# Layer-b sample phase: the sub-layer norm of the prompt tiles moved one sample earlier and partly split into half tiles

A Trainium2 kernel in raw Bass, reviewed for correctness before it was run.

## The reference

~~~python
import math
import jax, jax.numpy as jnp
from jax import lax
import numpy as np
D_MODEL = 1024
BATCH = 1
SEQ = 512
DEPTH = 2
DEC_BATCH = 8
DEC_SEQ = 16
PAST_LEN = 256
CHUNK = 64
Q_BLOCK = 128
N_A = DEPTH // 2
N_B = DEPTH - N_A
SB_HEADS = 16
SB_HEAD_DIM = D_MODEL // SB_HEADS
SB_WIDTH = SB_HEADS * SB_HEAD_DIM
DA_HEADS = 8
DA_HEAD_DIM = D_MODEL // (2 * DA_HEADS)
DA_V_DIM = 2 * DA_HEAD_DIM
DA_WIDTH = DA_HEADS * DA_V_DIM
DA_QK_WIDTH = DA_HEADS * 2 * DA_HEAD_DIM
ROT_DIM = DA_HEAD_DIM // 4
ROPE_THETA = 500000.0
NORM_EPS = 1e-6
MASK_VALUE = -1e30
kernel_name = "yoco_stickbreak_diffattn_stream_step"
def _rmsnorm(x, g):
    xf = x.astype(jnp.float32)
    y = xf * lax.rsqrt(jnp.mean(xf * xf, axis=-1, keepdims=True) + NORM_EPS)
    return (y * g.astype(jnp.float32)).astype(x.dtype)
def _adaln(c, w, b):
    return jnp.dot(jax.nn.silu(c), w) + b
def _rotary(x, pos):
    half = ROT_DIM // 2
    inv = ROPE_THETA ** (-jnp.arange(0, ROT_DIM, 2, dtype=jnp.float32) / ROT_DIM)
    ang = pos.astype(jnp.float32)[:, None] * inv[None, :]
    cos = jnp.cos(ang)[:, None, None, :]
    sin = jnp.sin(ang)[:, None, None, :]
    xr = x[..., :ROT_DIM].astype(jnp.float32)
    x1, x2 = xr[..., :half], xr[..., half:]
    rot = jnp.concatenate([x1 * cos - x2 * sin, x2 * cos + x1 * sin], axis=-1)
    return jnp.concatenate([rot.astype(x.dtype), x[..., ROT_DIM:]], axis=-1)
def _sweep(fn, q, q_pos):
    b, t = q.shape[0], q.shape[1]
    if t > Q_BLOCK and t % Q_BLOCK == 0:
        n = t // Q_BLOCK
        qb = jnp.moveaxis(q.reshape((b, n, Q_BLOCK) + q.shape[2:]), 1, 0)
        pb = q_pos.reshape(n, Q_BLOCK)
        out = lax.map(lambda a: fn(a[0], a[1]), (qb, pb))
        out = jnp.moveaxis(out, 0, 1)
        return out.reshape((b, t) + out.shape[3:])
    return fn(q, q_pos)
def _sb_block(q, q_pos, k, v, k_pos):
    z = jnp.einsum('bqhd,bkhd->bhqk', q, k, preferred_element_type=jnp.float32) * (SB_HEAD_DIM ** -0.5)
    mask = k_pos[None, :] < q_pos[:, None]
    log_beta = jax.nn.log_sigmoid(z)
    log_stay = jnp.where(mask, jax.nn.log_sigmoid(-z), 0.0)
    later = lax.cumsum(log_stay, axis=3, reverse=True) - log_stay
    a = jnp.where(mask, jnp.exp(log_beta + later), 0.0)
    return jnp.einsum('bhqk,bkhd->bqhd', a, v.astype(jnp.float32)).astype(v.dtype)
def _diff_block(q, q_pos, k, v, k_pos, lam):
    s = jnp.einsum('bqhcd,bkhcd->bhcqk', q, k, preferred_element_type=jnp.float32) * (DA_HEAD_DIM ** -0.5)
    mask = (k_pos[None, :] // CHUNK) <= (q_pos[:, None] // CHUNK)
    s = jnp.where(mask, s, MASK_VALUE)
    p = jax.nn.softmax(s, axis=-1)
    w = p[:, :, 0] - lam * p[:, :, 1]
    return jnp.einsum('bhqk,bkhe->bqhe', w, v.astype(jnp.float32))
def _trunk(x, c, q_pos, k_pos, caches, p):
    b, t, _ = x.shape
    new_ak, new_av = [], []
    for i in range(N_A):
        shift, scale, gate = jnp.split(_adaln(c, p['mod_w_a'][i], p['mod_b_a'][i]), 3, axis=-1)
        h = _rmsnorm(x, p['ln_pre_a'][i]) * (1.0 + scale[:, None, :]) + shift[:, None, :]
        q, k, v, g = jnp.split(jnp.dot(h, p['w_in_a'][i]), 4, axis=-1)
        q = q.reshape(b, t, SB_HEADS, SB_HEAD_DIM)
        k = k.reshape(b, t, SB_HEADS, SB_HEAD_DIM)
        v = v.reshape(b, t, SB_HEADS, SB_HEAD_DIM)
        new_ak.append(k)
        new_av.append(v)
        if caches is None:
            k_all, v_all = k, v
        else:
            k_all = jnp.concatenate([caches[0][i], k], axis=1)
            v_all = jnp.concatenate([caches[1][i], v], axis=1)
        o = _sweep(lambda qb, pb: _sb_block(qb, pb, k_all, v_all, k_pos), q, q_pos)
        y = jnp.dot(o.reshape(b, t, SB_WIDTH) * jax.nn.silu(g), p['w_out_a'][i])
        x = x + gate[:, None, :] * _rmsnorm(y, p['ln_post_a'][i])
    kv_shift, kv_scale = jnp.split(_adaln(c, p['mod_w_kv'], p['mod_b_kv']), 2, axis=-1)
    h = _rmsnorm(x, p['ln_kv']) * (1.0 + kv_scale[:, None, :]) + kv_shift[:, None, :]
    kb, vb = jnp.split(jnp.dot(h, p['w_kv_b']), 2, axis=-1)
    kb = _rotary(kb.reshape(b, t, DA_HEADS, 2, DA_HEAD_DIM), q_pos)
    vb = vb.reshape(b, t, DA_HEADS, DA_V_DIM)
    if caches is None:
        kb_all, vb_all = kb, vb
    else:
        kb_all = jnp.concatenate([caches[2], kb], axis=1)
        vb_all = jnp.concatenate([caches[3], vb], axis=1)
    for j in range(N_B):
        lambda_init = 0.8 - 0.6 * math.exp(-0.3 * (N_A + j))
        shift, scale, gate = jnp.split(_adaln(c, p['mod_w_b'][j], p['mod_b_b'][j]), 3, axis=-1)
        h = _rmsnorm(x, p['ln_pre_b'][j]) * (1.0 + scale[:, None, :]) + shift[:, None, :]
        q, g = jnp.split(jnp.dot(h, p['w_in_b'][j]), [DA_QK_WIDTH], axis=-1)
        q = _rotary(q.reshape(b, t, DA_HEADS, 2, DA_HEAD_DIM), q_pos)
        f32 = jnp.float32
        lam = (jnp.exp(jnp.sum(p['lambda_q1'][j].astype(f32) * p['lambda_k1'][j].astype(f32)))
               - jnp.exp(jnp.sum(p['lambda_q2'][j].astype(f32) * p['lambda_k2'][j].astype(f32)))
               + lambda_init)
        o = _sweep(lambda qb, pb: _diff_block(qb, pb, kb_all, vb_all, k_pos, lam), q, q_pos)
        o = (_rmsnorm(o, p['subln_b'][j]) * (1.0 - lambda_init)).astype(x.dtype)
        y = jnp.dot(o.reshape(b, t, DA_WIDTH) * jax.nn.silu(g), p['w_out_b'][j])
        x = x + gate[:, None, :] * _rmsnorm(y, p['ln_post_b'][j])
    return x, jnp.stack(new_ak, axis=0), jnp.stack(new_av, axis=0), kb, vb
def setup_inputs(seed: int = 0) -> dict:
    key = jax.random.key(seed)
    ks = jax.random.split(key, 32)
    f32 = jnp.float32
    D = D_MODEL
    sd = D ** -0.5
    def nrm(k, shape, s=1.0):
        return jax.random.normal(k, shape, f32) * s
    def gain(k, shape):
        return 1.0 + 0.05 * jax.random.normal(k, shape, f32)
    return {
        "x_prompt": nrm(ks[0], (BATCH, SEQ, D)),
        "x_sample": nrm(ks[1], (DEC_BATCH, DEC_SEQ, D)),
        "c_prompt": nrm(ks[2], (BATCH, D)),
        "c_sample": nrm(ks[3], (DEC_BATCH, D)),
        "cache_a_k": nrm(ks[4], (N_A, DEC_BATCH, PAST_LEN, SB_HEADS, SB_HEAD_DIM)),
        "cache_a_v": nrm(ks[5], (N_A, DEC_BATCH, PAST_LEN, SB_HEADS, SB_HEAD_DIM)),
        "cache_b_k": nrm(ks[6], (DEC_BATCH, PAST_LEN, DA_HEADS, 2, DA_HEAD_DIM)),
        "cache_b_v": nrm(ks[7], (DEC_BATCH, PAST_LEN, DA_HEADS, DA_V_DIM)),
        "ln_pre_a": gain(ks[8], (N_A, D)),
        "ln_post_a": gain(ks[9], (N_A, D)),
        "mod_w_a": nrm(ks[10], (N_A, D, 3 * D), sd),
        "mod_b_a": nrm(ks[11], (N_A, 3 * D), 0.02),
        "w_in_a": nrm(ks[12], (N_A, D, 4 * SB_WIDTH), sd),
        "w_out_a": nrm(ks[13], (N_A, SB_WIDTH, D), SB_WIDTH ** -0.5),
        "ln_kv": gain(ks[14], (D,)),
        "mod_w_kv": nrm(ks[15], (D, 2 * D), sd),
        "mod_b_kv": nrm(ks[16], (2 * D,), 0.02),
        "w_kv_b": nrm(ks[17], (D, DA_QK_WIDTH + DA_WIDTH), sd),
        "ln_pre_b": gain(ks[18], (N_B, D)),
        "ln_post_b": gain(ks[19], (N_B, D)),
        "mod_w_b": nrm(ks[20], (N_B, D, 3 * D), sd),
        "mod_b_b": nrm(ks[21], (N_B, 3 * D), 0.02),
        "w_in_b": nrm(ks[22], (N_B, D, DA_QK_WIDTH + DA_WIDTH), sd),
        "w_out_b": nrm(ks[23], (N_B, DA_WIDTH, D), DA_WIDTH ** -0.5),
        "lambda_q1": nrm(ks[24], (N_B, DA_HEAD_DIM), 0.1),
        "lambda_k1": nrm(ks[25], (N_B, DA_HEAD_DIM), 0.1),
        "lambda_q2": nrm(ks[26], (N_B, DA_HEAD_DIM), 0.1),
        "lambda_k2": nrm(ks[27], (N_B, DA_HEAD_DIM), 0.1),
        "subln_b": gain(ks[28], (N_B, DA_V_DIM)),
    }
def reference(x_prompt, x_sample, c_prompt, c_sample, cache_a_k, cache_a_v, cache_b_k, cache_b_v,
              ln_pre_a, ln_post_a, mod_w_a, mod_b_a, w_in_a, w_out_a,
              ln_kv, mod_w_kv, mod_b_kv, w_kv_b,
              ln_pre_b, ln_post_b, mod_w_b, mod_b_b, w_in_b, w_out_b,
              lambda_q1, lambda_k1, lambda_q2, lambda_k2, subln_b):
    params = {
        'ln_pre_a': ln_pre_a, 'ln_post_a': ln_post_a, 'mod_w_a': mod_w_a, 'mod_b_a': mod_b_a,
        'w_in_a': w_in_a, 'w_out_a': w_out_a,
        'ln_kv': ln_kv, 'mod_w_kv': mod_w_kv, 'mod_b_kv': mod_b_kv, 'w_kv_b': w_kv_b,
        'ln_pre_b': ln_pre_b, 'ln_post_b': ln_post_b, 'mod_w_b': mod_w_b, 'mod_b_b': mod_b_b,
        'w_in_b': w_in_b, 'w_out_b': w_out_b,
        'lambda_q1': lambda_q1, 'lambda_k1': lambda_k1, 'lambda_q2': lambda_q2, 'lambda_k2': lambda_k2,
        'subln_b': subln_b,
    }
    pos_p = jnp.arange(x_prompt.shape[1], dtype=jnp.int32)
    y_prompt, a_k_p, a_v_p, b_k_p, b_v_p = _trunk(x_prompt, c_prompt, pos_p, pos_p, None, params)
    past = cache_b_k.shape[1]
    t_new = x_sample.shape[1]
    q_pos_s = past + jnp.arange(t_new, dtype=jnp.int32)
    k_pos_s = jnp.arange(past + t_new, dtype=jnp.int32)
    y_sample, a_k_s, a_v_s, b_k_s, b_v_s = _trunk(
        x_sample, c_sample, q_pos_s, k_pos_s, (cache_a_k, cache_a_v, cache_b_k, cache_b_v), params)
    return (y_prompt, y_sample, a_k_p, a_v_p, b_k_p, b_v_p, a_k_s, a_v_s, b_k_s, b_v_s)
_drawn_inputs = setup_inputs
def setup_inputs(seed=0):
    import zlib
    import numpy as np
    out = dict(_drawn_inputs(seed))
    spreads = {}
    factors = {'mod_b_kv': 2.701, 'lambda_q1': 5.746, 'lambda_k1': 8.0}
    for name, (base, spread) in spreads.items():
        noise = np.random.default_rng([zlib.crc32(name.encode()), seed]).standard_normal(out[name].shape)
        drawn = base * np.exp(spread * noise) if base else spread * noise
        out[name] = __import__('jax').numpy.asarray(drawn.astype(out[name].dtype))
    for name, factor in factors.items():
        out[name] = (out[name] * factor).astype(out[name].dtype)
    return out
~~~

## The kernel before

This version passed the check below.

Parts that the change does not touch are left out, as marked.

~~~python
import math
from contextlib import ExitStack
import numpy as np
import concourse.bass as bass
from concourse import mybir
from concourse.alu_op_type import AluOpType as ALU
F32 = mybir.dt.float32
BF16 = mybir.dt.bfloat16
F32R = mybir.dt.float32r
ACT = mybir.ActivationFunctionType
AX = mybir.AxisListType
P = 128
D = 1024
KT = D // P
SEQ = 512
NT = SEQ // P
NSEQ = 8
NEW = 16
TT = NT + 1
TOK = TT * P
PAST = 256
PK = PAST // P
KEYS = PAST + NEW
PAIRS = 8
HD = 64
NC = 512
ROWS = 1 + NSEQ
SCALE = HD ** -0.5
EPS = 1e-6
NEG = -1e30
ROT = HD // 4
HALF = ROT // 2
LAMBDA_INIT = 0.8 - 0.6 * math.exp(-0.3)
HEAD = 8
UNITS = [(h, i) for i in (3, 2, 1, 0) for h in (0, 1)]
KB = 256
C_ID, C_SEL, C_EXP, C_EXS, C_COS, C_SIN, C_M0, C_M1 = 0, 128, 137, 265, 393, 433, 473, 474
C_PAIR = 475
C_SE2 = C_PAIR + 2 * P
C_N = C_SE2 + 2 * ROWS
# ... lines 41 to 68 left out
def build(nc, i, o):
    ctx = ExitStack()
    with ctx:
        def sb(name, shape, dt=F32):
            return ctx.enter_context(nc.sbuf_tensor(name, shape, dt))
        def sem(name):
            return ctx.enter_context(nc.semaphore(name))
        with nc.sbuf_tensor("arena_rounded", [P, 141 * KB], F32R) as rounded:
# ... lines 77 to 83 left out
        X, RA, RB, RC, RD, KN = (region(20) for _ in range(6))
        X_r, RA_r = (rounded[:, 20 * KB * n:20 * KB * (n + 1)] for n in range(2))
        WR, RH = region(16), region(5)
# ... lines 87 to 100 left out
        G = [sb(f"gate_{l}", [P, 2, D]) for l in "ab"]
# ... lines 102 to 120 left out
        PIECES = [(0, 1), (1, 2), (2, 4), (4, 6), (6, 8)]
        NF = len(PIECES)
        X_ORDER = [NT] + list(range(NT))
# ... lines 124 to 138 left out
        AT = cut(KN, 0, h=2, j=NT, q=NC)
# ... lines 140 to 157 left out
        WTW = P + NEW
# ... lines 159 to 162 left out
        ps = [ctx.enter_context(nc.psum_tensor(f"bank{b}", [P, NC], F32)) for b in range(8)]
# ... lines 164 to 194 left out
        SL = 4
# ... lines 196 to 223 left out
        BATCHES = SL * YA
# ... lines 225 to 257 left out
        NORM_DVE = [NT] + list(range(NT))
# ... lines 259 to 298 left out
        ALL = [("s", 0), ("s", 1)] + [("p", k) for k in range(KT)]
        MIXED = [("s", 0), ("p", 0), ("p", 1), ("p", 2), ("s", 1), ("p", 3)] + [("p", k) for k in range(4, KT)]
        HALVES = [[("s", 0)] + [("p", k) for k in range(4)], [("p", k) for k in range(4, KT)] + [("s", 1)]]
        OPENING = [("q", 0), ("p", 0), ("q", 1), ("p", 1)]
# ... lines 303 to 306 left out
        STAGES = [("xa", OPENING, (6, 7)), ("qa", ALL, (6,)), ("ka", ALL, (6,)),
# ... lines 308 to 354 left out
        H_BASE = {"xa": 0, "ya": KT, "kv": 2 * KT, "b": 3 * KT, "yb": 4 * KT}
# ... lines 356 to 387 left out
        def _(sp):
# ... lines 389 to 532 left out
            for q in range(2):
                sp.wait_ge(d_out[q], 16 * 4 * NSEQ // 4)
            sp.dma_start(obuf[:, NT, :], o_rows.rearrange("s q n -> (s q) n")).then_inc(s_oin, 16)
            load(SL * YB + 2)
            load(SL * YB + 3)
# ... lines 538 to 596 left out
        def _(act):
# ... lines 598 to 608 left out
            def x_root(a, n):
                act.wait_ge(s_ss, n)
                nc.scalar.activation(ss[:, a:a + 1], ss[:, a:a + 1], ACT.Sqrt, bias=epsilon[:, :], scale=1.0 / D)\
                    .then_inc(s_sqrt, 1)
            def w_high(n):
                if n >= SL * len(chunks):
                    return
# ... lines 616 to 667 left out
            def g_high(l, p, b):
                act.wait_ge(s_gw[l][b], (p - b) * 8 + 16)
                act.wait_ge(s_g[l], p * 2 + (HEAD - 2))
                nc.scalar.activation(whl[:, b, 0, :], wraw[b], ACT.Copy).then_inc(s_ghi[l], 1)
            def stream(c0, c1, split=1, ahead=0, gates=None):
                for n in range(SL * c0, SL * c1):
                    if SL * c0 + split <= n + 1 < SL * c1 + ahead:
# ... lines 675 to 695 left out
            for n, (kind, k) in tr_of["xa"]:
                if kind == "p":
# ... lines 698 to 701 left out
                    if k % 2 and k < KT - 1:
                        w_high(k // 2 + 1)
            nc.scalar.activation(small[:, 5:6], const[:, C_ID:C_ID + 1], ACT.Sigmoid)
            stream(A0, YA, SL, gates=0)
            def modulate(dst):
                for idx, (n, (kind, k)) in enumerate(tr_of["xb"]):
                    if kind == "s":
                        continue
                    act.wait_ge(s_tr, n + 1)
                    affine(dst[:, k, 0:SEQ], k, tr_bank(n, (kind, k)), 2)
                    h_high("kv", k)
                    if k in (2, 4):
                        w_high(SL * B0 + (2 if k == 2 else 3))
            act.wait_ge(s_stored["ak"], 32)
            def read_g(l, p, half):
                act.wait_ge(s_g[l], p * 2 + (HEAD + half + 1))
                nc.scalar.activation(gT[l][:, p, 320 * half:320 * (half + 1)], ps[7][:, 0:320], ACT.Copy).then_inc(s_gr[l], 1)
            act.wait_ge(s_mdone, task_end[NF + 3])
            def sig(p, u):
# ... lines 721 to 733 left out
            def gate_sig(p):
                act.wait_ge(s_gr[0], p * 2 + (HEAD + 2))
                act.wait_ge(a_gg, p + HEAD)
                nc.scalar.activation(gsig, gT[0][:, p, :], ACT.Sigmoid).then_inc(a_gs, 1)
# ... lines 738 to 768 left out
            def split_samples(src, ready):
                for j in range(2):
                    ready(j)
                    part = (slice(None), slice(4 * j, 4 * j + 4), slice(SEQ, TOK))
                    nc.scalar.activation(hhi[part], src[part], ACT.Copy).then_inc(s_hhs, 1)
            SPLITS = {0: 0, 1: 1, 2: 2, 4: 3, 5: 4}
            W_SPLITS = {3: SL * YA, 6: SL * YA + 1}
            def sample_a(s, b, more):
# ... lines 777 to 780 left out
                if s in W_SPLITS:
                    w_high(W_SPLITS[s])
                for g in range(2):
                    act.wait_ge(c_t, s * 2 + (HEAD + g + 1))
# ... lines 785 to 797 left out
            for s in range(NSEQ - 1):
                sample_a(s, s % 2, True)
            sample_a(NSEQ - 1, 1, False)
            for k in (5, 6, 7):
# ... lines 802 to 823 left out
            def read_o(p, u):
                act.wait_ge(b_o, p * NT + (HEAD + u + 1))
                nc.scalar.activation(obuf[:, NT - 1 - u, bass.ts(p, P)], ps[6][:, 0:P], ACT.Copy,
                                     scale=small[:, 34 + 4 * u:35 + 4 * u]).then_inc(b_or, 1)
            def pair_b(p, b, more):
# ... lines 829 to 832 left out
                        exps(p + 1, 0)
                    read_wt(p, u)
                    if u:
                        read_o(p, u - 1)
                    if u == 1:
                        read_g(1, p, 0)
                        if more:
                            g_high(1, p + 1, 1 - b)
                if more:
                    read_o(p, NT - 1)
                read_g(1, p, 1)
            read_group("q2b", 0, qbT)
            exps(0, 0)
            for idx in range(1, NT):
                read_group("q2b", idx, qbT)
            with act.Fori(0, PAIRS // 2 - 1) as it:
                for b in range(2):
                    pair_b(it * 2 + b, b, True)
            pair_b(PAIRS - 2, 0, True)
            pair_b(PAIRS - 1, 1, False)
            read_group("q2b", NT, qbT)
            def exps_s(s):
                for g in range(2):
                    act.wait_ge(d_nb, s * 2 + (HEAD + g + 1))
                    act.wait_ge(d_wt, s + HEAD)
                    nc.scalar.activation(spr[:, g, :], ps[2 + g][:, 0:KEYS], ACT.Exp, bias=small[:, 18 + g:19 + g],
                                         scale=SCALE, accum_out=small[:, 20 + g:21 + g]).then_inc(d_p, 1)
            def squares(t):
                act.wait_ge(s_oss, t + HEAD)
                nc.scalar.activation(osq, obuf[:, t, :].rearrange("p (c n) -> p c n", c=2), ACT.Square).then_inc(s_osq, 1)
            def sample_b(s, b, more, tile=None, silus=()):
                if more:
                    read_k(ktcb, bank_b, d_kt, d_krA, s + 1)
                if s == NT + 1:
                    head_root(slice(0, NT * PAIRS), 1)
                if s == NSEQ - 2:
                    act.wait_ge(s_gr[1], HEAD + 2 * PAIRS)
                    w_high(SL * YB)
                act.wait_ge(d_wt, s + (HEAD + 1))
                act.wait_ge(d_o, s + HEAD)
                nc.scalar.activation(swT[:, 0:2, 0:P], ps[4][:, 0:2 * P].rearrange("p (k n) -> p k n", k=2), ACT.Copy)
                nc.scalar.activation(swT[0:NEW, 2, 0:P], ps[4][0:NEW, 2 * P:3 * P], ACT.Copy).then_inc(d_wtr, 1)
                if s == NT + 1:
                    nc.scalar.activation(small[:, 5:6], const[:, C_ID:C_ID + 1], ACT.Exp)
                if more:
                    exps_s(s + 1)
                if tile is not None:
                    squares(tile)
                for k in silus:
                    silu(1, k)
                if not more:
                    h_high("yb", 0)
                act.wait_ge(d_o, s + (HEAD + 1))
                if s >= 4:
                    act.wait_ge(d_out[s // 2 % 2], s // 4 * 64)
                nc.scalar.activation(osb[:, s % 4], ps[5][:, 0:2 * P], ACT.Copy).then_inc(d_or, 1)
            def head_root(columns, n):
                act.wait_ge(s_ov, n)
                nc.scalar.activation(osum[:, columns], osum[:, columns], ACT.Sqrt).then_inc(s_osr, 1)
            act.wait_ge(b_t, HEAD + NT * PAIRS)
            read_k(ktcb, bank_b, d_kt, d_krA, 0)
            read_o(PAIRS - 1, NT - 1)
            exps_s(0)
            for s in range(NSEQ - 1):
                sample_b(s, s % 2, True, s if s < NT else None, (0,) if s == NSEQ - 2 else ())
            sample_b(NSEQ - 1, 1, False, silus=(1,))
            silu(1, 2)
            w_high(SL * YB + 1)
            silu(1, 3)
            h_high("yb", 1)
            silu(1, 4)
            h_high("yb", 2)
            for k in (5, 6, 7):
                silu(1, k)
            act.wait_ge(s_oin, 16)
            squares(NT)
            h_high("yb", 3)
            h_high("yb", 4)
            head_root(slice(NT * PAIRS, TT * PAIRS), 2)
            for k in (5, 6, 7):
                h_high("yb", k)
            split_samples(gT[1], lambda j: wait_group_read(act, "og", ("s", j)))
            stream(YB, len(chunks), 2)
        @block.vector
        def _(dve):
            chain = [0]
            def link(ins):
                chain[0] += 1
                ins.then_inc(s_dve, 1)
                dve.wait_ge(s_dve, chain[0])
            for s in (a_gg, a_ex, a_mul, a_or, c_ex, c_mul, c_od, c_krV, b_mx, b_nb, b_rc, b_c1, b_w, d_mx, d_nb, d_rc, d_rs,
                      d_cm, d_krV, s_oss, *s_glo):
                dve.sem_inc(s, HEAD)
            nc.vector.memset(cT[:, :, ROWS:32], 0.0).then_inc(s_cz, 1)
            nc.vector.memset(epsilon[:, :], EPS).then_inc(s_cz, 1)
            def inverse_root(a, pos=None):
                dve.wait_ge(s_sqrt, (a if pos is None else pos) + 1)
                nc.vector.reciprocal(rstd[:, a:a + 1], ss[:, a:a + 1]).then_inc(s_rstd, 1)
            def normed(stage, dst, t, done, pos=None):
                a = TT * stage + t
                dve.wait_ge(s_rstd, (a if pos is None else pos) + 1)
                nc.vector.tensor_scalar(dst[:, t, :], x[:, t, :], rstd[:, a:a + 1], None, ALU.mult).then_inc(done, 1)
            def read_partial(m):
                if m >= 2:
# ... lines 937 to 949 left out
            def finish_task(n):
# ... lines 951 to 953 left out
                if pos < NF:
                    k, w = slice(*PIECES[pos]), PIECES[pos][1] - PIECES[pos][0]
                    sh, sc = (mod_bank(n)[:, w * ROWS * a:w * ROWS * (a + 1)].rearrange("p (k r) -> p k r", k=w) for a in range(2))
                    b0, b1, ln = (t_[:, a, k].unsqueeze(2).to_broadcast([P, w, ROWS]) for t_, a in ((biasT, 0), (biasT, 1), (lnT, 0)))
                    scale = modT[:, 1, k, :]
                    link(nc.vector.tensor_tensor(scale, sc, b1, ALU.add))
                    link(nc.vector.tensor_scalar(scale, scale, 1.0, None, ALU.add))
                    link(nc.vector.tensor_tensor(scale, scale, ln, ALU.mult))
                    nc.vector.tensor_tensor(modT[:, 0, k, :], sh, b0, ALU.add).then_inc(s_mdone, 1)
                elif c < 4:
                    vi = {"a": 0, "kv": 2, "b": 4}[group] + c // 2
                    dst = modT[:, vi, :, :]
                    split = dst.rearrange("p (h f) r -> p h f r", h=2)
                    bias = biasT[:, vi, :].rearrange("p (h f) -> p h f", h=2).unsqueeze(3).to_broadcast([P, 2, 4, ROWS])
                    src = mod_bank(n)[:, 0:KT * ROWS].rearrange("p (f h r) -> p h f r", f=4, h=2)
                    if vi % 2 == 0:
                        nc.vector.tensor_tensor(split, src, bias, ALU.add).then_inc(s_mdone, 1)
                    else:
                        link(nc.vector.tensor_tensor(split, src, bias, ALU.add))
                        ln = lnT[:, vi // 2, :].unsqueeze(2).to_broadcast([P, KT, ROWS])
                        link(nc.vector.tensor_scalar(dst, dst, 1.0, None, ALU.add))
                        nc.vector.tensor_tensor(dst, dst, ln, ALU.mult).then_inc(s_mdone, 1)
                else:
                    layer = 0 if group == "a" else 1
                    half = slice(NC * (c - 4), NC * (c - 3))
                    dve.wait_ge(s_gb, 64)
                    dst = G[layer][:, r, half]
                    link(nc.vector.tensor_tensor(dst, ps[7][:, :], gvec[layer][0][:, half], ALU.add))
                    nc.vector.tensor_tensor(dst, dst, gvec[layer][1][:, half], ALU.mult).then_inc(s_mdone, 1)
            def w_low(n):
                if n >= SL * len(chunks):
# ... lines 985 to 993 left out
            def y_bias(layer):
                dve.wait_ge(s_pjA, freed[(YA, YB)[layer], NT][0][1])
                nc.vector.tensor_scalar(yvar[:, 1, :], ysq[:, 0, :], EPS, None, ALU.add).then_inc(s_yv, 1)
            def y_gated(ci, t):
                c = chunks[ci][2]
# ... lines 999 to 1020 left out
            def read(ci):
                kind, c = chunks[ci][0], chunks[ci][2]
                if kind[0] == "y":
                    if c == 1:
                        return y_end(int(ci >= YB))
# ... lines 1026 to 1029 left out
                for t in range(TT):
                    for e, v_ in freed[ci, t]:
                        if e == "dve":
                            dve.wait_ge(s_pj, TT * ci + t + 1)
                            nc.vector.tensor_copy(dst_of[kind][:, t, NC * (c % 2):NC * (c % 2 + 1)], ps[t][:, :])\
                                .then_inc(s_pjV, 1)
                    if ci == YB - 1 and t < NT:
# ... lines 1037 to 1042 left out
            def g_low(l, p, b):
                dve.wait_ge(s_ghi[l], p + (HEAD + 1))
                nc.vector.tensor_tensor(whl[:, b, 1, :], wraw[b], whl[:, b, 0, :].bitcast(F32), ALU.subtract)\
                    .then_inc(s_glo[l], 1)
            def stream(c0, c1, split=1, ahead=0, gates=None):
                for n in range(SL * c0, SL * c1):
                    ci, s = divmod(n, SL)
# ... lines 1050 to 1054 left out
                    for stage, idx in beside_slot(n):
                        read_group(stage, idx, tr_out[stage])
                    if gates is not None and n == SL * c1 - 1:
                        g_low(gates, 0, 0)
                    if (n, 0) in task_at:
# ... lines 1060 to 1205 left out
            def sample_low(src, n):
                for j in range(2):
                    dve.wait_ge(s_hhs, 2 * n + j + 1)
                    part = (slice(None), slice(4 * j, 4 * j + 4), slice(SEQ, TOK))
                    nc.vector.tensor_tensor(hlo[part], src[part], hhi[part].bitcast(F32), ALU.subtract).then_inc(s_hls, 1)
            def take_o(s):
# ... lines 1212 to 1217 left out
            for s in range(NSEQ):
# ... lines 1219 to 1227 left out
                if s - 1 in (0, 1, 2, 4, 5):
                    h_low("ya", (0, 1, 2, None, 3, 4)[s - 1])
                if s - 1 in (3, 6):
                    w_low(SL * YA + (s - 1) // 6)
# ... lines 1232 to 1238 left out
            for j in range(2):
                part = (slice(None), slice(4 * j, 4 * j + 4), slice(SEQ, TOK))
                nc.vector.tensor_tensor(qT[part], qT[part], gT[0][part], ALU.mult).then_inc(s_gs, 1)
            sample_low(qT, 0)
            h_low("ya", KT - 1)
            stream(YA, B0, split=2)
            def both(idx):
                n, (kind, k) = tr_of["xb"][idx]
                dve.wait_ge(s_tr, n + 1)
                if kind == "p":
                    dve.wait_ge(s_trA, tr_done(n, "act"))
                    prompt_affine(hb32, n, k, 4).then_inc(s_trV, 1)
# ... lines 1251 to 1280 left out
            def maxes(p, u):
# ... lines 1282 to 1288 left out
                dve.wait_ge(b_mx, p * NT + (HEAD + u + 1))
                nc.vector.tensor_scalar(nb, mx, -SCALE, None, ALU.mult).then_inc(b_nb, 1)
            def combine(p, u):
                w = P * (NT - u)
# ... lines 1293 to 1296 left out
                dve.wait_ge(b_rc, p * NT + (HEAD + u + 1))
                nc.vector.scalar_tensor_tensor(small[:, c1:c1 + 1], small[:, l:l + 1], small[:, r + 1:r + 2], neglam[:, :],
                                               ALU.mult, ALU.mult).then_inc(b_c1, 1)
                dve.wait_ge(b_c1, p * NT + (HEAD + u + 1))
                nc.vector.scalar_tensor_tensor(pr[:, u % 2, 0, 0:w], pr[:, u % 2, 1, 0:w], small[:, c1:c1 + 1],
                                               pr[:, u % 2, 0, 0:w], ALU.mult, ALU.add).then_inc(b_w, 1)
            def pair_b(p, b, more):
                for u in range(NT):
                    combine(p, u)
                    if u == 2 and more:
                        g_low(1, p + 1, 1 - b)
                    if u < 2:
                        maxes(p, u + 2)
                    elif more:
                        maxes(p + 1, u - 2)
            maxes(0, 0)
            dve.wait_ge(s_lamx, 1)
            link(nc.vector.tensor_tensor(small[:, 10:11], small[:, 3:4], small[:, 2:3], ALU.subtract))
            link(nc.vector.tensor_scalar(neglam[:, :], small[:, 10:11], -LAMBDA_INIT, None, ALU.add))
            link(nc.vector.scalar_tensor_tensor(sgn[:, :], const[:, C_M1:C_M1 + 1], neglam[:, 0:1],
                                                const[:, C_M0:C_M0 + 1], ALU.mult, ALU.add))
            read_group("q2b", 1, qbT)
            maxes(0, 1)
            read_group("q2b", 3, qbT)
            with dve.Fori(0, PAIRS // 2 - 1) as it:
                for b in range(2):
                    pair_b(it * 2 + b, b, True)
            rotate_tile(NT)
            pair_b(PAIRS - 2, 0, True)
            pair_b(PAIRS - 1, 1, False)
            def soft_s(s):
                for g in range(2):
                    dve.wait_ge(d_s, s * 2 + (HEAD + g + 1))
                    nc.vector.tensor_reduce(small[:, 16 + g:17 + g], ps[2 + g][:, 0:KEYS], AX.X, ALU.max).then_inc(d_mx, 1)
                    dve.wait_ge(d_mx, s * 2 + (HEAD + g + 1))
                    nc.vector.tensor_scalar(small[:, 18 + g:19 + g], small[:, 16 + g:17 + g], -SCALE, None, ALU.mult)\
                        .then_inc(d_nb, 1)
                for g in range(2):
                    dve.wait_ge(d_p, s * 2 + (HEAD + g + 1))
                    nc.vector.reciprocal(small[:, 22 + g:23 + g], small[:, 20 + g:21 + g]).then_inc(d_rc, 1)
                    dve.wait_ge(d_rc, s * 2 + (HEAD + g + 1))
                    nc.vector.tensor_tensor(small[:, 24 + g:25 + g], small[:, 22 + g:23 + g], sgn[:, :], ALU.mult)\
                        .then_inc(d_rs, 1)
                    dve.wait_ge(d_rs, s * 2 + (HEAD + g + 1))
                    nc.vector.tensor_scalar(cmat[:, g, :], const[:, C_PAIR + P * g:C_PAIR + P * (g + 1)],
                                            small[:, 24 + g:25 + g], None, ALU.mult).then_inc(d_cm, 1)
            def head_sums(t):
                dve.wait_ge(s_osq, t + (HEAD + 1))
                out = osum[:, bass.ts(t, PAIRS)]
                nc.vector.tensor_reduce(out, osq.rearrange("p c (h e) -> p c h e", e=P), AX.X, ALU.add).then_inc(s_oss, 1)
            def head_variance(c0, c1):
                dve.wait_ge(s_oss, HEAD + c1)
                c = slice(PAIRS * c0, PAIRS * c1)
                nc.vector.tensor_scalar(osum[:, c], osum[:, c], 1.0 / P, EPS, ALU.mult, ALU.add).then_inc(s_ov, 1)
            def head_scale(n, c0, c1):
                c = slice(PAIRS * c0, PAIRS * c1)
                dve.wait_ge(s_osr, n)
                link(nc.vector.reciprocal(osum[:, c], osum[:, c]))
            def head_norm(t):
                o3 = obuf[:, t, :].rearrange("p (h e) -> p h e", h=PAIRS)
                rms = osum[:, PAIRS * t:PAIRS * (t + 1)].unsqueeze(2).to_broadcast([P, PAIRS, P])
                nc.vector.tensor_tensor(o3, o3, rms, ALU.mult).then_inc(s_og, 1)
            def gate_groups(groups):
                for n, grp in groups:
                    dve.wait_ge(s_tr, n + 1)
                    dve.wait_ge(s_gact, KT if grp[0] == "s" else grp[1] + 1)
                    nc.vector.scalar_tensor_tensor(tr_dst(gT[1], grp), tr_bank(n, grp), subs[:, 0:1], tr_dst(gT[1], grp),
                                                   ALU.mult, ALU.mult).then_inc(s_trV, 1)
            dve.wait_ge(b_t, HEAD + NT * PAIRS)
            dve.wait_ge(b_o, HEAD + NT * PAIRS - 1)
            for s in range(NSEQ):
                read_k(ktcb, bank_b, d_kt, d_krV, s)
                if s == NSEQ - 1:
                    head_norm(2)
                soft_s(s)
                if 0 < s <= NT:
                    head_sums(s - 1)
                if s == NT:
                    head_variance(0, NT)
                if s == NT + 2:
                    head_scale(1, 0, NT)
                    head_norm(0)
                    head_norm(1)
            head_norm(3)
            og = tr_of["og"]
            gate_groups(og[0:1])
            w_low(SL * YB)
            h_low("yb", 0)
            gate_groups(og[1:2])
            gate_groups(og[2:3])
            h_low("yb", 1)
            w_low(SL * YB + 1)
            gate_groups(og[3:4])
            h_low("yb", 2)
            gate_groups(og[4:6])
            head_sums(NT)
            head_variance(NT, TT)
            h_low("yb", 3)
            gate_groups(og[6:7])
            head_scale(2, NT, TT)
            head_norm(NT)
            gate_groups(og[7:8])
            h_low("yb", 4)
            gate_groups(og[8:10])
            sample_low(gT[1], 1)
            for k in (5, 6, 7):
                h_low("yb", k)
            stream(YB, len(chunks), 2)
        @block.tensor
        def _(pe):
            for s in (a_z, a_t, a_av, c_kt, c_z, c_t, c_av, c_ot, b_s, b_t, b_o, d_kt, d_s, d_wt, d_o, *s_g):
                pe.sem_inc(s, HEAD)
            mm, tp = nc.tensor.matmul, nc.tensor.transpose
            def keep_warm(bank, n):
                for _ in range(n):
                    mm(bank[:, 0:P], ident, ident, start=True, stop=True)
            def parts(out, a, w, start, stop):
                (ah, al), (wh, wl) = a, w
# ... lines 1415 to 1417 left out
            def second(n):
# ... lines 1419 to 1425 left out
                if pos < NF:
                    for f in range(2 * (PIECES[pos][1] - PIECES[pos][0])):
                        last = mm(bank[:, ROWS * f:ROWS * (f + 1)], m[:, P * f:P * (f + 1)],
                                  const[:, C_SEL:C_SEL + ROWS], start=True, stop=True)
                elif c < 4:
                    for f in range(4):
                        last = mm(bank[:, 2 * ROWS * f:2 * ROWS * (f + 1)], m[:, P * f:P * (f + 1)],
                                  const[:, C_SE2:C_SE2 + 2 * ROWS], start=True, stop=True)
                else:
                    r0 = HD * ((pos - NF) % 2)
# ... lines 1436 to 1438 left out
                                  start=a == 0, stop=a == 1)
                last.then_inc(s_mout, 1)
            def first_mod(n):
                pe.wait_ge(s_first[n], 32)
                if n:
                    pe.wait_ge(s_mdone, n)
                for kk in range(2):
                    for j in range(4):
                        last = mm(ps[5][32 * j:32 * j + 32, 0:first[n].shape[2]], cT[:, 4 * kk + j, :], first[n][:, 4 * kk + j, :],
                                  start=kk == 0, stop=kk == 1)
                last.then_inc(s_macc, 1)
            def side_mods(m):
                ci, s = divmod(m, SL)
                if s == 0:
                    pe.wait_ge(s_msum, NF + ci)
                    pe.wait_ge(s_mdone, NF)
                pe.wait_ge(s_mw[m % 2], 16 * (m // 2 + 1))
                for b in range(2):
                    for kk in range(2):
                        j = 2 * b + kk
                        last = mm(ps[5][32 * j:32 * j + 32, :], cT[:, 2 * s + kk, :], batch_buffer(m)[:, kk, NC * b:NC * (b + 1)],
                                  start=s == 0, stop=s == SL - 1, skip_group_check=True)
                last.then_inc(s_mu, 1)
            def turn(stage, idx):
                src = tr_src[stage]
                n, (kind, k) = tr_of[stage][idx]
                same = [m for m in range(n) if uses[m][1] == uses[n][1]]
                if same:
                    wait_tr_read(pe, same[-1])
                if stage == "og":
                    pe.wait_ge(s_og, NT if kind == "p" else TT)
                for b in range(PIECES[k][1] - PIECES[k][0] if kind == "q" else 4):
                    t, f = (b, k) if kind == "p" else (NT, PIECES[k][0] + b if kind == "q" else 4 * k + b)
                    if stage == "xa":
                        if idx == 1 and t == X_ORDER[-1]:
                            keep_warm(ps[0], 7)
                        pe.wait_ge(s_xh0, X_ORDER.index(t) + 1)
                    if stage == "og" and t == NT:
                        f = 2 * (f % 4) + f // 4
                    if stage == "xb":
                        pe.wait_ge(s_xh, NORM_DVE.index(t) + 1)
                    last = tp(ps[uses[n][1]][:, P * b:P * (b + 1)], src[:, t, P * f:P * (f + 1)], ident)
                last.then_inc(s_tr, 1)
            tr_src = {"xa": xh, "qa": qnat, "ka": knat, "xb": xh2, "kb": kbn, "q1b": qbn, "q2b": qbn, "og": obuf}
            natural_ready = {"qa": lambda: wait_chunk_read(pe, A0 + 1), "ka": lambda: wait_chunk_read(pe, A0 + 3),
                             "kb": lambda: pe.wait_ge(s_rot, 1), "q1b": lambda: pe.wait_ge(s_rot, 2)}
            def project(ci, name):
                steps = [(k, t) for k in range(KT) for t in range(TT)]
                if ci >= YA - 1:
                    if ci in (YA + 1, YB + 1):
                        order = tiles(ci)
                        steps[-4 * TT:] = [(k, t) for k0 in (4, 6) for t in order[:2] for k in (k0, k0 + 1)] \
                            + [(k, t) for t in order[2:] for k in range(4, KT)]
                    else:
                        steps[-2 * TT:] = [(k, t) for t in range(TT) for k in (KT - 2, KT - 1)]
                if ci == YA:
                    steps = [(k, t) for k in range(2) for t in range(NT)] + [(0, NT), (1, NT)] + steps[2 * TT:]
                if ci == YB:
                    late = [(k, NT) for k in range(KT // 2)]
                    early = [(k, t) for k in range(KT // 2) for t in range(NT)]
                    steps = early + late + steps[TT * KT // 2:]
                opens = {k: steps.index(next(st for st in steps if st[0] == k)) for k in range(KT)}
                ends = {k: max(n for n, st in enumerate(steps) if st[0] == k) for k in range(KT)}
                for step, (k, t) in enumerate(steps):
# ... lines 1503 to 1505 left out
                    n = SL * ci + s
                    for what, n_ in start_steps.get((k, t), []) if ci == A0 else []:
                        if what == "first":
                            first_mod(n_)
# ... lines 1510 to 1513 left out
                    if step == opens[k]:
                        if kk == 0:
                            pe.wait_ge(s_wlo, n + 1)
                        for stage, idx in beside.get((ci, k), []):
                            if idx == 0:
                                natural_ready[stage]()
# ... lines 1520 to 1532 left out
                    if kk and s < SL - 1:
                        last.then_inc(s_wu, 1)
                    for m in batches_at.get((n, kk), ()):
                        side_mods(m)
                    if (n, kk) in task_at:
# ... lines 1538 to 1554 left out
            def gate(l, p, b, n):
                half, kq = divmod(n, 4)
                if n == 0:
                    pe.wait_ge(s_glo[l], p + (HEAD + 1))
                if kq == 0:
                    pe.wait_ge(s_gr[l], p * 2 + (HEAD + half))
                w = [whl[:, b, a, :].rearrange("p (k n) -> p k n", k=KT) for a in range(2)]
                for k in (2 * kq, 2 * kq + 1):
                    tt = slice(320 * half, 320 * (half + 1))
                    last = parts(ps[7][:, 0:320], (w[0][:, k, :], w[1][:, k, :]), (hhi[:, k, tt], hlo[:, k, tt]),
                                 k == 0, k == KT - 1)
                if kq == 3:
                    last.then_inc(s_g[l], 1)
            def scores_a(p, two):
                for u in (2 * two, 2 * two + 1):
                    h, q = UNITS[u]
                    rows, w = slice(HD * h, HD * (h + 1)), P * (q + 1)
                    pe.wait_ge(a_sig, p * 8 + (HEAD + u - 3))
                    mm(ps[u % 4][:, 0:w], qT[rows, p, P * q:P * (q + 1)], kT[rows, p, 0:w], start=True, stop=True)
                for u in (2 * two, 2 * two + 1):
                    q = UNITS[u][1]
                    mm(ps[u % 4][:, P * q:P * (q + 1)], identb, mask_sb, start=False, stop=True, skip_group_check=True)\
                        .then_inc(a_z, 1)
            def turn_a(p, u):
# ... lines 1579 to 1584 left out
            def values_a(p):
                pe.wait_ge(a_at, p * 8 + (HEAD + 8))
                pe.wait_ge(a_or, p + HEAD)
                for j in range(NT):
                    for h in range(2):
                        last = mm(ps[6][HD * h:HD * (h + 1), P * j:SEQ], v[:, j, P * p + HD * h:P * p + HD * (h + 1)],
                                  AT[:, h, j, P * j:SEQ], start=j == 0, stop=True, skip_group_check=True)
                last.then_inc(a_av, 1)
            def pair_a(p, b, more):
# ... lines 1594 to 1611 left out
            for p in range(PAIRS):
                pair_a(p, p % 2, p + 1 < PAIRS)
            def turn_k(kcs, order_of, bank, done, k_in, pieces, ready, s, gates_read=None):
                pe.wait_ge(k_in[s % 2], 16 * pieces * (s // 2 + 1))
                for c in range(4):
                    if c == 2 and gates_read is not None:
                        pe.wait_ge(gates_read, HEAD + 2 * PAIRS)
                    n = order_of.index(("k", s, c))
# ... lines 1620 to 1626 left out
                    last.then_inc(ready, 1)
            def read_a(kind, s, c):
                if kind == "o":
                    pe.wait_ge(c_od, HEAD + s + 1)
                else:
                    pe.wait_ge((c_krA, c_krV)[c % 2], HEAD + 2 * s + c // 2 + 1)
            def read_b(kind, s, c):
                pe.wait_ge((d_krA, d_krV)[c % 2], HEAD + 2 * s + c // 2 + 1)
            def scores_s(s, ktcs, b, q, k_read, staged, ready, free, add_mask):
# ... lines 1636 to 1758 left out
            for p in range(PAIRS):
                pair_b(p, p % 2, p + 1 < PAIRS)
            def sample_b(s, b, more):
                if more:
                    turn_k(kcb, turned_b, bank_b, read_b, d_k, 1, d_kt, s + 1)
# ... lines 1764 to 1798 left out
_OUTS = [("y_p", (1, SEQ, D)), ("y_s", (NSEQ, NEW, D)), ("ak_p", (1, 1, SEQ, 16, HD)), ("av_p", (1, 1, SEQ, 16, HD)),
         ("bk_p", (1, SEQ, 8, 2, HD)), ("bv_p", (1, SEQ, 8, P)), ("ak_s", (1, NSEQ, NEW, 16, HD)),
         ("av_s", (1, NSEQ, NEW, 16, HD)), ("bk_s", (NSEQ, NEW, 8, 2, HD)), ("bv_s", (NSEQ, NEW, 8, P))]
def kernel(**inputs):
# ... lines 1803 to 1818 left out
    ins = {n: nc.dram_tensor(f"in_{n}", x.shape, F32, kind="ExternalInput").ap() for n, x in arrays.items()}
    outs = {n: nc.dram_tensor(f"out_{n}", shape, F32, kind="ExternalOutput").ap() for n, shape in _OUTS}
    ins["x_scratch"] = nc.dram_tensor("x_scratch", (P, TT, D), F32, kind="Internal").ap()
    ins["o_scratch"] = nc.dram_tensor("o_scratch", (NSEQ, NEW, 2, 4, P), F32, kind="Internal").ap()
# ... lines 1823 to 1826 left out
~~~

## The change

The prompt rows of the layer-b attention output need squares, head sums, a root and a scaling before the "og" transposes. The change starts that pipeline one sample earlier, with `squares(0)` directly after `exps_s(0)` and `head_root` at sample 4. `head_norm` can now process half a tile, and two halves run on the vector engine while it would otherwise wait for the exponentials of samples 6 and 7. `s_og` therefore counts half tiles, and `w_high(SL * YB)` moves behind the latency-critical exponentials of sample 7.

~~~diff
--- before.py
+++ after.py
@@ -859,26 +859,26 @@
                                          scale=SCALE, accum_out=small[:, 20 + g:21 + g]).then_inc(d_p, 1)
             def squares(t):
                 act.wait_ge(s_oss, t + HEAD)
                 nc.scalar.activation(osq, obuf[:, t, :].rearrange("p (c n) -> p c n", c=2), ACT.Square).then_inc(s_osq, 1)
-            def sample_b(s, b, more, tile=None, silus=()):
+            def sample_b(s, b, more, silus=()):
                 if more:
                     read_k(ktcb, bank_b, d_kt, d_krA, s + 1)
-                if s == NT + 1:
+                if s == NT:
                     head_root(slice(0, NT * PAIRS), 1)
-                if s == NSEQ - 2:
-                    act.wait_ge(s_gr[1], HEAD + 2 * PAIRS)
-                    w_high(SL * YB)
                 act.wait_ge(d_wt, s + (HEAD + 1))
                 act.wait_ge(d_o, s + HEAD)
                 nc.scalar.activation(swT[:, 0:2, 0:P], ps[4][:, 0:2 * P].rearrange("p (k n) -> p k n", k=2), ACT.Copy)
                 nc.scalar.activation(swT[0:NEW, 2, 0:P], ps[4][0:NEW, 2 * P:3 * P], ACT.Copy).then_inc(d_wtr, 1)
-                if s == NT + 1:
+                if s == NT:
                     nc.scalar.activation(small[:, 5:6], const[:, C_ID:C_ID + 1], ACT.Exp)
                 if more:
                     exps_s(s + 1)
-                if tile is not None:
-                    squares(tile)
+                if s + 1 < NT:
+                    squares(s + 1)
+                if s == NSEQ - 2:
+                    act.wait_ge(s_gr[1], HEAD + 2 * PAIRS)
+                    w_high(SL * YB)
                 for k in silus:
                     silu(1, k)
                 if not more:
                     h_high("yb", 0)
@@ -892,10 +892,11 @@
             act.wait_ge(b_t, HEAD + NT * PAIRS)
             read_k(ktcb, bank_b, d_kt, d_krA, 0)
             read_o(PAIRS - 1, NT - 1)
             exps_s(0)
+            squares(0)
             for s in range(NSEQ - 1):
-                sample_b(s, s % 2, True, s if s < NT else None, (0,) if s == NSEQ - 2 else ())
+                sample_b(s, s % 2, True, (0,) if s == NSEQ - 2 else ())
             sample_b(NSEQ - 1, 1, False, silus=(1,))
             silu(1, 2)
             w_high(SL * YB + 1)
             silu(1, 3)
@@ -1323,15 +1324,17 @@
                     pair_b(it * 2 + b, b, True)
             rotate_tile(NT)
             pair_b(PAIRS - 2, 0, True)
             pair_b(PAIRS - 1, 1, False)
-            def soft_s(s):
+            def soft_s(s, tile=None):
                 for g in range(2):
                     dve.wait_ge(d_s, s * 2 + (HEAD + g + 1))
                     nc.vector.tensor_reduce(small[:, 16 + g:17 + g], ps[2 + g][:, 0:KEYS], AX.X, ALU.max).then_inc(d_mx, 1)
                     dve.wait_ge(d_mx, s * 2 + (HEAD + g + 1))
                     nc.vector.tensor_scalar(small[:, 18 + g:19 + g], small[:, 16 + g:17 + g], -SCALE, None, ALU.mult)\
                         .then_inc(d_nb, 1)
+                if tile is not None:
+                    head_norm(tile, 0, 1)
                 for g in range(2):
                     dve.wait_ge(d_p, s * 2 + (HEAD + g + 1))
                     nc.vector.reciprocal(small[:, 22 + g:23 + g], small[:, 20 + g:21 + g]).then_inc(d_rc, 1)
                     dve.wait_ge(d_rc, s * 2 + (HEAD + g + 1))
@@ -1351,12 +1354,13 @@
             def head_scale(n, c0, c1):
                 c = slice(PAIRS * c0, PAIRS * c1)
                 dve.wait_ge(s_osr, n)
                 link(nc.vector.reciprocal(osum[:, c], osum[:, c]))
-            def head_norm(t):
-                o3 = obuf[:, t, :].rearrange("p (h e) -> p h e", h=PAIRS)
-                rms = osum[:, PAIRS * t:PAIRS * (t + 1)].unsqueeze(2).to_broadcast([P, PAIRS, P])
-                nc.vector.tensor_tensor(o3, o3, rms, ALU.mult).then_inc(s_og, 1)
+            def head_norm(t, a=0, b=2):
+                half = PAIRS // 2
+                o3 = obuf[:, t, :].rearrange("p (h e) -> p h e", h=PAIRS)[:, half * a:half * b, :]
+                rms = osum[:, PAIRS * t + half * a:PAIRS * t + half * b].unsqueeze(2).to_broadcast([P, half * (b - a), P])
+                nc.vector.tensor_tensor(o3, o3, rms, ALU.mult).then_inc(s_og, b - a)
             def gate_groups(groups):
                 for n, grp in groups:
                     dve.wait_ge(s_tr, n + 1)
                     dve.wait_ge(s_gact, KT if grp[0] == "s" else grp[1] + 1)
@@ -1365,20 +1369,19 @@
             dve.wait_ge(b_t, HEAD + NT * PAIRS)
             dve.wait_ge(b_o, HEAD + NT * PAIRS - 1)
             for s in range(NSEQ):
                 read_k(ktcb, bank_b, d_kt, d_krV, s)
-                if s == NSEQ - 1:
-                    head_norm(2)
-                soft_s(s)
-                if 0 < s <= NT:
-                    head_sums(s - 1)
-                if s == NT:
+                if s >= NT + 2:
+                    head_norm(s - (NT + 2))
+                soft_s(s, {NT + 2: 2, NT + 3: 3}.get(s))
+                if s < NT:
+                    head_sums(s)
+                if s == NT - 1:
                     head_variance(0, NT)
-                if s == NT + 2:
+                if s == NT + 1:
                     head_scale(1, 0, NT)
-                    head_norm(0)
-                    head_norm(1)
-            head_norm(3)
+            head_norm(2, 1, 2)
+            head_norm(3, 1, 2)
             og = tr_of["og"]
             gate_groups(og[0:1])
             w_low(SL * YB)
             h_low("yb", 0)
@@ -1465,9 +1468,9 @@
                 same = [m for m in range(n) if uses[m][1] == uses[n][1]]
                 if same:
                     wait_tr_read(pe, same[-1])
                 if stage == "og":
-                    pe.wait_ge(s_og, NT if kind == "p" else TT)
+                    pe.wait_ge(s_og, 2 * (NT if kind == "p" else TT))
                 for b in range(PIECES[k][1] - PIECES[k][0] if kind == "q" else 4):
                     t, f = (b, k) if kind == "p" else (NT, PIECES[k][0] + b if kind == "q" else 4 * k + b)
                     if stage == "xa":
                         if idx == 1 and t == X_ORDER[-1]:
~~~

## The check

The check is the build for the chip, then a run in the instruction-level simulator with its race detector on. The run must end, and the outputs must be finite and agree with the reference within bounds. The ways it can end:

A. it passes
B. a data race: two accesses to the same memory (SBUF, PSUM or DRAM) that nothing orders, a PSUM bank conflict among them
C. a semaphore race: a wait that different increments can meet, or an increment or clear that is not ordered with a wait and can change what the wait sees
D. deadlock or hang: instructions wait on each other for ever, whether the build finds the cycle, the simulator stops, or the run times out
E. NaN or inf turns up in an output or on the way
F. wrong values: finite, but they differ from the reference by more than the check allows
G. a read of memory that was never written or still holds another tile's data, or an access out of bounds
H. the build refuses the kernel: no space, an operand or instruction that the hardware rules do not allow, or a check of the builder such as low-precision accumulation
I. the chip stops the program with an error

## The review, before the run

**obuf, tile 0 (highest risk).** `read_o(PAIRS - 1, NT - 1)` has u = 3, so it writes `obuf[:, 0, 896:1024]` on the scalar engine and increments `b_or`. `squares(0)` reads all of `obuf[:, 0, :]` on the same engine. Its own wait, `act.wait_ge(s_oss, t + HEAD)`, is `s_oss >= 8`, which the opening `sem_inc` already meets. Between the two stand only the two activations of `exps_s(0)`. Their waits are `d_nb` at 9 and 10, and `d_wt >= 8`, which the preset meets.

Program order is not enough in this kernel. `gate_sig` waits on `s_gr[0]`, which the scalar engine itself raises in `read_g`, before it reads `gT[0]`. The vector engine has `link` for the same reason. The Trainium skill, page "VectorE: DVE Perf Modes", reports stale same-engine reads when no semaphore intervenes, a ScalarE case included.

The old position had a chain. `exps_s(0)` raised `d_p`, `soft_s(0)` raised `d_cm`, the tensor engine turned the weights and raised `d_wt` to 9, and `sample_b(0)` waited for that 9 before `squares(0)`. Every link came after `read_o(7, 3)`. The new position comes before that wait.

What remains is `d_nb(0)`, which follows `d_s(0)` and the key reads. The scalar `read_k(…, 0)` is issued before `read_o(7, 3)`, so its `d_krA` does not cover that write. The race is closed if the tensor engine waits for the last `b_or` before the scores of sample 0. That code is not shown. The vector wait `b_o, HEAD + NT * PAIRS - 1` asks for 31 units rather than 32. This suggests that the keys of sample 0 are turned before the last output matmul, so no bank-6 reuse need force a final `b_or` wait that early. This is the place that deserves the least trust.

**Other tiles.** `squares(1)` to `squares(3)` follow `d_wt` waits that come after `exps_s(0)`, so all `read_o` writes are ordered before them.

**osq.** It has one buffer. Square t waits for `s_oss >= 8 + t`, and the sum of tile t waits for `s_osq >= 9 + t`. Writer and reader alternate. An alias of `osq` with pair-phase memory looks safe, since `read_o(7, 3)` waits for all 32 of `b_o` and `b_t` is complete.

**osum.** Sums 0 to 3 end in vector trip 3, and `head_variance(0, NT)` waits for `s_oss >= 12`. `head_root` in `sample_b(4)` waits for `s_ov >= 1`. `head_scale` in trip 5 waits for `s_osr >= 1` and is linked. The first `head_norm` is in trip 6. Safe.

**Deadlock.** `head_sums(s)` follows `soft_s(s)` and needs `squares(s)`. The scalar engine issues that directly after `exps_s(s)`, and it needs only the previous sum. The root in `sample_b(4)` precedes `exps_s(5)`, and its producer ran in trip 3. No cycle is visible.

**s_og.** Tiles 0 and 1 give 2 + 2, and the four half tiles give 4, so 8 = 2·NT. Tile NT gives 2 more, so 10 = 2·TT. The waits match. The increment of 2 on a compute instruction is unusual but has one producer.

**Shapes.** With PAIRS = 8, half = 4. The slices 0:4 and 4:8 of `o3` match osum columns 8t to 8t+4 and 8t+4 to 8t+8. The defaults cover the whole tile. `soft_s` calls `head_norm` only after it is defined.

**In-place scaling.** `head_norm` overwrites obuf only after the squares of that tile were awaited through `s_osq`. Every half tile is written once.

**w_high(SL * YB).** It still follows the `s_gr[1]` wait and precedes `silu(1, 0)`. The matching `w_low` runs after the sample loop.

**Tables and numerics.** Sqrt runs between `exps_s(4)` and `exps_s(5)`, and the dummy Exp moved with it. The arithmetic is unchanged.

Chances: A 0.34, B 0.53, C 0.02, D 0.03, E 0.01, F 0.02, G 0.01, H 0.04, I 0.00

Forecast: B

## The result

The version failed with a data race.

~~~text
RaceCondition: Single-core race (core 0)
READ(arena) without proper synchronization with prior op WRITE(arena) which is Activation instruction #670, but this READ is only synchronized with Activation instructions through #669.
Prior Instruction I-2144 : ACT Activation wait:S[b_o_ready]>=40 out=[dt.float32@arena_set+896:[[36096, 128], [1, 128]]] in=[dt.float32@bank6_set:[[512, 128], [1, 128]], 0, dt.float32@small_set+46:[[64, 128], [1, 1]], 0] func=ActivationFunctionType.Copy  update:S[b_o_read]++1
Current Instruction I-2152 : ACT Activation wait:S[o_sums]>=8 out=[dt.float32@arena_set+12800:[[36096, 128], [640, 2], [1, 512]]] in=[dt.float32@arena_set:[[36096, 128], [1, 1024]], 0, 1, 0] func=ActivationFunctionType.Square  update:S[o_squares]++1
~~~

## The repair

A later version passed the same check. Against the failing version:

~~~diff
--- before.py
+++ after.py
@@ -887,18 +887,19 @@
                     act.wait_ge(d_out[s // 2 % 2], s // 4 * 64)
                 nc.scalar.activation(osb[:, s % 4], ps[5][:, 0:2 * P], ACT.Copy).then_inc(d_or, 1)
             def head_root(columns, n):
                 act.wait_ge(s_ov, n)
                 nc.scalar.activation(osum[:, columns], osum[:, columns], ACT.Sqrt).then_inc(s_osr, 1)
             act.wait_ge(b_t, HEAD + NT * PAIRS)
             read_k(ktcb, bank_b, d_kt, d_krA, 0)
             read_o(PAIRS - 1, NT - 1)
             exps_s(0)
+            act.wait_ge(b_or, HEAD + NT * PAIRS)
             squares(0)
             for s in range(NSEQ - 1):
                 sample_b(s, s % 2, True, (0,) if s == NSEQ - 2 else ())
             sample_b(NSEQ - 1, 1, False, silus=(1,))
             silu(1, 2)
             w_high(SL * YB + 1)
             silu(1, 3)
             h_high("yb", 1)
             silu(1, 4)
~~~

## Why

**The fault.** The change adds one call to the scalar engine's code, ahead of the sample loop:

`read_o(PAIRS - 1, NT - 1)`
`exps_s(0)`
`squares(0)`

`read_o(7, 3)` writes `obuf[:, NT - 1 - u, bass.ts(p, P)]`, which is tile 0, columns 896 to 1023. `squares(0)` reads all 1024 columns of that tile. Both run on the scalar engine, and no semaphore wait between them covers the write.

**The message decoded.** The prior instruction waits for `b_o_ready >= 40`. In `read_o` that is `p * NT + (HEAD + u + 1)` = 28 + 8 + 3 + 1 = 40, so p = 7 and u = 3. Its scale operand is `small_set+46`, which is 34 + 4·3. Its output starts at +896 = 7·128 and is 128 wide.

The current instruction is a Square over 1024 columns from `arena_set`. It waits for `o_sums >= 8`, which is `t + HEAD` with t = 0. The vector engine's opening `sem_inc` on `s_oss` already meets that wait, so it orders nothing.

**One instruction short.** The read is ordered after scalar instructions through #669, and the write is #670. In between come the two activations of `exps_s(0)`, which wait for `d_nb` at 9 and 10 and for `d_wt >= 8`. `d_wt >= 8` is the preset. `d_nb` follows the scores of sample 0, and those need the key copies made by `read_k(..., 0)`. That `read_k` is issued just before `read_o(7, 3)`. An ordering that reaches the end of `read_k` and stops before `read_o` would give exactly "through #669". This reading is probable, but the bodies of `read_k` and `scores_s` are among the lines left out.

**Why the earlier version passed.** There, `squares(0)` stood inside `sample_b(0)`, after `act.wait_ge(d_wt, s + (HEAD + 1))`, which is `d_wt >= 9`. The exponentials of sample 0 come after `read_o(7, 3)` in scalar order and raise `d_p`. The vector engine waits for `d_p` and raises `d_cm`. The turned weights follow, and then `d_wt`. The message counts ordering "through" an instruction, so a wait that depends on those later exponentials also covers #670. The tensor-engine part of this chain is not printed.

**The repair.** One line is added before `squares(0)`:

`act.wait_ge(b_or, HEAD + NT * PAIRS)`

The target is 8 + 32 = 40. `read_o` raises `b_or` by one per call, for 8 pairs of 4 units, and #670 makes the last increment. That the count starts at 8 must be set in a line left out. Otherwise the wait could never reach 40, and the repaired version ran to its end. The wait is on the completion of the write itself, so it cures the race and does not merely silence the check. It stands after `exps_s(0)`, so it does not hold back those exponentials.

**What has nothing to do with it.** The repair is that single line. The half-tile `head_norm`, the doubled `s_og` counts, the moved `head_root`, the moved `w_high(SL * YB)` and the calls `squares(1)` to `squares(3)` all remain, and that version passes. Those later squares sit behind the `d_wt` wait of their own `sample_b`.

**Not settled.** The evidence does not show whether the tensor engine waits for the last `b_or` anywhere between this point and `d_wt`. A wait on the `d_p` of sample 0 in place of `b_or` should also cover the write, by the argument above; not run.

## On a chip

The hazard is a real kind: the Trainium skill, page "VectorE: DVE Perf Modes", reports stale same-engine reads on trn2 with no semaphore, including a ScalarE accumulator output used as the next op's scale. Harm would be stale head-7 squares, and so a wrong root, for the rows of prompt tile 0. Here two Exp activations stand between write and read, and the page says one intervening DVE op removed its effect, so nothing shown decides whether this instance would go wrong on a chip.

## The review in hindsight

The review named the fault and chose the right letter. The deciding step was to set aside program order and ask which semaphore carries the write: "The scalar `read_k(…, 0)` is issued before `read_o(7, 3)`, so its `d_krA` does not cover that write." That agrees with the tool's "through #669". It also compared the old position with the new one and found the `d_wt >= 9` link that had been lost.

One flaw is real, though it did not change the letter. It cited the skill page for stale same-engine reads "when no semaphore intervenes" and left out that the page found one intervening DVE op enough to remove the effect. Two activations intervene here, so the page supports the rule more than it shows harm in this case.

## What to carry to other kernels

When an instruction moves earlier on its engine, list the waits it used to stand behind and ask which of them ordered its inputs, including inputs that the same engine wrote. A wait already met by a preset count orders nothing that runs after the preset. A wait that depends only on work issued before the producing write does not cover that write, so wait on the semaphore the write itself increments, and check that the count waited for cannot be reached without that increment.
